# A change to a kernel

A Trainium2 kernel in Tile. Each change is traced through the code before it is run; then its result is given, and at the end why.

## The inputs

From the reference program:

~~~python
D_MODEL = 1024
BATCH = 1
SEQ = 1024
DEPTH = 1
DEC_BATCH = 8
DEC_SEQ = 4
PAST_LEN = 8192
PAGE_SIZE = 128
N_META = 16
CHUNK = 64
BR_WIDTH = 512
N_BRANCH = 4
GLA_HEADS = 4
GLA_DK = 64
GLA_DV = BR_WIDTH // GLA_HEADS
GLA_LOWRANK = 16
GLA_GATE_NORM = 16.0
HG_HEADS = 4
HG_EXPAND = BR_WIDTH // HG_HEADS
HG_DV = BR_WIDTH // HG_HEADS
ML_HEADS = 4
ML_DH = BR_WIDTH // ML_HEADS
CONV_WIDTH = 31
CONV_CH = BR_WIDTH
EPS = 1e-6
LB_FLOOR = 1e-30
IN_SPLITS = (
    GLA_HEADS * GLA_DK, GLA_HEADS * GLA_DK, BR_WIDTH, GLA_LOWRANK, BR_WIDTH,
    HG_HEADS * HG_EXPAND, HG_HEADS * HG_EXPAND, HG_HEADS * HG_DV, BR_WIDTH,
    BR_WIDTH, BR_WIDTH, BR_WIDTH, ML_HEADS, ML_HEADS, BR_WIDTH, BR_WIDTH,
    CONV_CH, CONV_CH, BR_WIDTH,
    N_BRANCH * D_MODEL,
)
D_IN = sum(IN_SPLITS)
kernel_name = "hybrid_gla_hgrn2_mlstm_conformer_step"
_first_inputs = setup_inputs
_narrow_inputs = setup_inputs
~~~

The reference program's inputs, by name, type and shape:

~~~text
x_prompt: float32 [1, 1024, 1024]
x_sample: float32 [8, 4, 1024]
state_gla: float32 [1, 8, 4, 64, 128]
state_hgrn: float32 [1, 8, 4, 128, 128]
state_mlstm_C: float32 [1, 8, 4, 128, 128]
state_mlstm_n: float32 [1, 8, 4, 128]
state_mlstm_m: float32 [1, 8, 4]
state_conv: float32 [1, 8, 30, 512]
meta_tokens: float32 [16, 1024]
norm_w: float32 [1, 1024]
w_in: float32 [1, 1024, 11800]
gla_wgk2: float32 [1, 16, 256]
gla_bgk: float32 [1, 256]
gla_norm: float32 [1, 128]
hg_lb_logits: float32 [1, 512]
hg_norm: float32 [1, 128]
ml_bi: float32 [1, 4]
ml_bf: float32 [1, 4]
ml_norm: float32 [1, 512]
conv_w: float32 [1, 31, 512]
conv_b: float32 [1, 512]
conv_ln_g: float32 [1, 512]
conv_ln_b: float32 [1, 512]
w_branch: float32 [1, 4, 512, 1024]
w_out: float32 [1, 1024, 1024]
final_norm: float32 [1024]
~~~

## The kernel

This version passes the check below. Parts that the changes do not touch are left out, as marked.

~~~python
from contextlib import ExitStack
import numpy as np
import concourse.bass as bass
import concourse.tile as tile
import concourse.bacc as bacc
from concourse import mybir
from concourse.bass_utils import run_bass_kernel_spmd as _run
from concourse._compat import with_exitstack
from concourse.masks import make_identity
F32 = mybir.dt.float32
F32R = mybir.dt.float32r
I32 = mybir.dt.int32
U8 = mybir.dt.uint8
AF = mybir.ActivationFunctionType
ALU = mybir.AluOpType
AX = mybir.AxisListType
PSUM = bass.MemoryType.PSUM
DRAM = bass.MemoryType.DRAM
NM, NPR, NSEQ, NDEC = 16, 1024, 8, 4
NP = NM + NPR
NT = NP + NSEQ * NDEC
NY = NT - NM
D = 1024
P = 128
EPS = 1e-6
BIG = 1.0e30
KD = D // P
OFF = {}
# ... lines 29 to 35 left out
DIN = _o
GA = [(0, 358), (358, 358), (716, 356)]
GY = [(16, 352), (368, 352), (720, 352)]
HT = NT // 2
HS = HT // 2
KH = KD // 2
NDIR = 4
LEVELS = [1, 2, 4, 8, 16, 32, 64]
TAIL = NT - NPR
PK = {}
# ... lines 46 to 50 left out
NPK = _o
def _level_span(h):
    return NT if h <= 2 else (NP if h <= 8 else NPR)
@with_exitstack
def trunk(ctx, tc, hx, w_in, w_sm, w_br, w_out, pk, wgk2, mlb, fnorm, s_gla, s_hg, s_c, s_n, s_m, s_cv,
# ... lines 56 to 58 left out
    V, S, G, T, DMA = nc.vector, nc.scalar, nc.gpsimd, nc.tensor, nc.sync
    cst = ctx.enter_context(tc.tile_pool(name="cst", bufs=1))
    dr = ctx.enter_context(tc.tile_pool(name="dr", bufs=1, space=DRAM))
    pools, opened = {}, {}
    def open_pool(name, **kw):
        opened[name] = tc.tile_pool(name=name, reuse_waits="tile", **kw)
        pools[name] = opened[name].__enter__()
        return pools[name]
    def close_pools(*names):
        for n in names:
            opened.pop(n).__exit__(None, None, None)
    def acc_tile(name="acc"):
        return pools["pa"].tile([P, 512], F32, name=name, tag="acc")
# ... lines 72 to 74 left out
    def const(name, shape, src, dt=F32):
        t = cst.tile(shape, dt, name=name, tag=name)
        DMA.dma_start(t, src)
        return t
    S.preload_act_table_set("natural_log_exp_and_others")
    ident = cst.tile([P, P], F32, name="ident", tag="ident")
    make_identity(nc, ident)
    ones = cst.tile([P, 1], F32, name="ones", tag="ones")
    G.memset(ones, 1.0)
    onesb = cst.tile([P, 2], F32, name="onesb", tag="onesb")
# ... lines 85 to 87 left out
    mhalf = cst.tile([P, 1], F32, name="mhalf", tag="mhalf")
    G.memset(mhalf, -0.5)
    pkt = const("pkt", [P, NPK], pk)
    def col(name, i=0):
        return pkt[:, PK[name][0] + i:PK[name][0] + i + 1]
    def mmt(name):
        return pools["pm"].tile([P, 512], F32, name=name, tag="mm")
    def rsqrt(v, r0=0):
        G.tensor_tensor(v, v, mhalf[r0:r0 + v.shape[0], 0:1].broadcast_to(list(v.shape)), ALU.pow)
        return v
    zscr = dr.tile([16, P, NY], F32, name="zscr", tag="zscr")
    rscr = dr.tile([16, NT], F32, name="rscr", tag="rscr")
    fscr = dr.tile([2, P, NT], F32, name="fscr", tag="fscr")
    gscr = dr.tile([32, P, NY], F32, name="gscr", tag="gscr")
    cscr = dr.tile([4, P, NY], F32, name="cscr", tag="cscr")
    xscr = dr.tile([2, P, KH, HT], F32, name="xscr", tag="xscr")
    sscr = dr.tile([16, P, NY], F32, name="sscr", tag="sscr")
    yscr = dr.tile([4, P, NY], F32, name="yscr", tag="yscr")
    def load_raw(src, c0, kd=KD):
        raw = pools["wp"].tile([P, KD, P], F32, name="wraw", tag="wraw")
        src = src if c0 is None else src[:, c0:c0 + P].rearrange("(k p) m -> p k m", p=P)
        DMA.dma_start(raw[:, :kd], src)
        return raw
    def split_w(raw, kd=KD, E=None, pool="wp"):
        hi = pools[pool].tile([P, KD, P], F32R, name="wh", tag="wh", bufs=2)
        lo = pools[pool].tile([P, KD, P], F32R, name="wl", tag="wl", bufs=2)
        S.activation(hi[:, :kd], raw[:, :kd], AF.Copy)
        (E or G).tensor_tensor(lo[:, :kd], raw[:, :kd], hi[:, :kd], ALU.subtract)
        return hi, lo
    def load_w(src, c0, kd=KD):
        return split_w(load_raw(src, c0, kd), kd)
    xp = open_pool("xp", bufs=1, side="right")
    xh = xp.tile([P, KD, NT], F32R, name="xh", tag="xh")
    xl = xp.tile([P, KD, NT], F32R, name="xl", tag="xl")
    with tc.tile_pool(name="x0", bufs=9, side="right", reuse_waits="tile") as x0:
        hs = []
        def load_h(i):
            n = min(P, NT - i * P)
            h = x0.tile([P, D], F32, name="h", tag="h")
            DMA.dma_start(h[:n], hx[i * P:i * P + n, :])
            hs.append((h, n))
        for i0 in (0, 3, 6):
            for i in range(i0, i0 + 3):
                load_h(i)
                h, n = hs[i]
                ss = x0.tile([P, 1], F32, name="ss", tag="ss", bufs=9)
                sq = x0.tile([P, D], F32, name="sq", tag="sq", bufs=1)
# ... lines 135 to 152 left out
    def mm3(ps, wh, wl, ah, al, kd, order=None):
        for i, k in enumerate(order or range(kd)):
            T.matmul(ps, wh(k), ah(k), start=(i == 0), stop=False)
            T.matmul(ps, wh(k), al(k), start=False, stop=False)
            T.matmul(ps, wl(k), ah(k), start=False, stop=(i == kd - 1))
    def proj_w(hi, lo, groups, evac):
        for t0, n in groups:
            ps = acc_tile()
            mm3(ps[:, :n], lambda k: hi[:, k, :], lambda k: lo[:, k, :],
                lambda k: xh[:, k, t0:t0 + n], lambda k: xl[:, k, t0:t0 + n], KD)
            evac(ps[:, :n], t0, n)
    def proj(sec, i, groups, evac):
        hi, lo = load_w(w_in, OFF[sec] + i * P)
        proj_w(hi, lo, groups, evac)
    xs = {}
    UW = 30 + NP
    STB = {"p1": 2, "u2": 2, "p5": 1, "u3": 2, "g11": 2, "sg": 2}
    def gtl(tag, shape, bufs=1, name=None, dt=F32):
        return pools["gph"].tile(shape, dt, name=name or tag, tag=tag, bufs=bufs)
    def stt(tag, name=None):
        return gtl(tag, [P, HT], STB[tag], name)
    def gate_direct(j, late=None, w=None, tmp=None):
        def ev(ps, t0, n):
            if late is not None:
                S.activation(late[:, t0 - NM:t0 - NM + n], ps, AF.Sigmoid)
                return
            g = (tmp() if tmp else stt("g11", "gd"))[:, :n]
            S.activation(g, ps, AF.Sigmoid)
            DMA.dma_start(gscr[j, :, t0 - NM:t0 - NM + n], g)
        proj_w(*(w or load_w(w_in, OFF["gate"] + j * P)), GY, ev)
    def combine_x():
        pool = open_pool("xs", bufs=1, side="right")
        sh = pool.tile([P, 3, KH, HT], F32R, name="sh", tag="sh")
        sl = pool.tile([P, 3, KH, HT], F32R, name="sl", tag="sl")
        for i, t in enumerate((xh, xl)):
            DMA.dma_start(xscr[i], t[:, 0:KH, HT:].bitcast(F32))
        s1 = [gtl("u", [P, 2, HT], name="s1a"), gtl("y", [P, 2, HT], name="s1b")]
        def put(dh, dl, r):
            S.activation(dh, r, AF.Copy)
            V.tensor_tensor(dl, r, dh, ALU.subtract)
        for k in range(KH):
# ... lines 194 to 201 left out
            for i, r in enumerate((r11, r21, r12)):
                put(sh[:, i, k], sl[:, i, k], r)
        for k in range(KH):
            put(xh[:, k, HT:], xl[:, k, HT:], s1[k // 2][:, k % 2])
        a = lambda k0, t0: (xh[:, k0:k0 + KH, t0:t0 + HT], xl[:, k0:k0 + KH, t0:t0 + HT])
        xs.update(a11=a(0, 0), a12=a(KH, 0), a22=a(KH, HT), s1=a(0, HT), s2=(sh[:, 0], sl[:, 0]),
                  s3=(sh[:, 1], sl[:, 1]), s4=(sh[:, 2], sl[:, 2]))
    def pair(c0, c1, c11, c12, c22, c21):
        wp = pools["gph"]
        r0, r1 = load_raw(w_in, c0), load_raw(w_in, c1)
        b11, b21, b12, b22 = r0[:, :KH], r0[:, KH:], r1[:, :KH], r1[:, KH:]
        w1 = split_w(r0)
        ta = wp.tile([P, KD, P], F32, name="ta", tag="tt", bufs=2)
# ... lines 215 to 218 left out
        tb = wp.tile([P, KD, P], F32, name="tb", tag="tt", bufs=2)
# ... lines 220 to 224 left out
        ps = lambda tag: [pools["ps"].tile([P, 512], F32, name="s" + tag, tag="a" if tag == "a" else "r",
                                           bufs=2 if tag == "a" else 5)[:, :HS] for _ in range(2)]
        def prod(w, o, x, s, out, start, stop):
            xa, xb = (t[:, :, s * HS:(s + 1) * HS] for t in xs[x])
            for k in range(KH):
                wh, wl = w[0][:, o + k], w[1][:, o + k]
                T.matmul(out, wh, xa[:, k], start=start and k == 0, stop=False, skip_group_check=True)
                T.matmul(out, wh, xb[:, k], start=False, stop=False, skip_group_check=True)
                T.matmul(out, wl, xa[:, k], start=False, stop=stop and k == KH - 1, skip_group_check=True)
        h = lambda t, s: t[:, s * HS:(s + 1) * HS]
        a, b, c = ps("a"), ps("b"), ps("c")
        p1, u2 = stt("p1"), stt("u2")
        for s in range(2):
            prod(w1, 0, "a11", s, a[s], True, True)
            S.activation(h(p1, s), a[s], AF.Copy)
        for s in range(2):
            prod(w2, KH, "s2", s, b[s], True, True)
            V.tensor_tensor(h(u2, s), h(p1, s), b[s], ALU.add)
        p5, u3 = stt("p5"), stt("u3")
        for s in range(2):
            prod(w2, 0, "s1", s, c[s], True, True)
            S.activation(h(p5, s), c[s], AF.Copy)
        for s in range(2):
            prod(w1, KH, "a12", s, a[s], False, True)
            c11(s, a[s])
        d = ps("d")
        for s in range(2):
            prod(w3, 0, "s3", s, d[s], True, True)
            S.activation(h(u3, s), d[s], AF.Copy)
        V.tensor_tensor(u3, u3, p5, ALU.add)
        V.tensor_tensor(u3, u3, u2, ALU.add)
        c22(u3)
        for s in range(2):
            prod(w4, 0, "s4", s, c[s], False, True)
            V.tensor_tensor(h(p1, s), h(u2, s), c[s], ALU.add)
        c12(p1)
        for s in range(2):
            prod(w3, KH, "a22", s, d[s], False, True)
            V.tensor_tensor(h(u2, s), h(u2, s), d[s], ALU.add)
        c21(u2)
    def pair_to(sec, i, dst, func, times=False, base=0):
        g11 = stt("g11")
        o = OFF[sec] + i * P
        i += base
        def c11(s, ps):
            g = g11[:, s * HS:(s + 1) * HS]
            S.activation(g, ps, func)
            if times:
                V.tensor_tensor(g, ps, g, ALU.mult)
            if s == 1:
                DMA.dma_start(dst[i, :, 0:HT - NM], g11[:, NM:])
        def rest(j, second):
            def ev(t):
                if times:
                    sg = stt("sg")
                    S.activation(sg, t, func)
                    V.tensor_tensor(t, t, sg, ALU.mult)
                elif func != AF.Copy:
                    S.activation(t, t, func)
                if second:
                    DMA.dma_start(dst[j, :, HT - NM:], t)
                else:
                    DMA.dma_start(dst[j, :, 0:HT - NM], t[:, NM:])
            return ev
        pair(o, o + P, c11, rest(i + 1, False), rest(i + 1, True), rest(i, True))
    def conv_pair(i):
        u = gtl("u", [P, UW + NSEQ * 34])
        us = u[:, UW:].rearrange("p (s x) -> p s x", x=34)
        G.memset(u[:, 0:30], 0.0)
        def c11(s, ps):
            S.activation(u[:, 30 + s * HS:30 + (s + 1) * HS], ps, AF.Sigmoid)
        def c12(t):
            V.tensor_tensor(u[:, 30:30 + HT], t, u[:, 30:30 + HT], ALU.mult)
        held = []
        def c21(t):
            S.activation(t, t, AF.Sigmoid)
            m = NP - HT
            V.tensor_tensor(u[:, 30 + HT:UW], held[0][:, :m], t[:, :m], ALU.mult)
            x3 = lambda v: v[:, m:].rearrange("p (s j) -> p s j", j=NDEC)
            V.tensor_tensor(us[:, :, 30:34], x3(held[0]), x3(t), ALU.mult)
        pair(OFF["cb"] + i * P, OFF["ca"] + i * P, c11, c12, held.append, c21)
        return u, us
    def conv_taps(i, u, us):
# ... lines 308 to 310 left out
        ps = mmt("cvp")
        for a in range(2):
            T.transpose(ps[:, 120 * a:120 * a + 120], cvT[:, a], ident[:120, :120])
        S.activation(us[:, :, 0:30], ps[:, :240].rearrange("p (s j) -> p s j", j=30), AF.Copy)
        y = gtl("y", [P, NY])
        w = lambda j: col("conv_w", i * 31 + j)
# ... lines 317 to 319 left out
        pr = tc.cur_priority
        tc.cur_priority = pr + 700
        win = y[:, :NDEC * NSEQ * 31].rearrange("p (t s j) -> p t s j", s=NSEQ, j=31)
        for t in range(NDEC):
            V.tensor_tensor(win[:, t], us[:, :, t:t + 31], w31.unsqueeze(1).broadcast_to([P, NSEQ, 31]), ALU.mult)
        V.tensor_reduce(ysm, win, AX.X, ALU.add)
        V.tensor_scalar(y[:, NPR:], y[:, NPR:], col("conv_b", i), None, ALU.add)
        V.tensor_scalar(ymain, u[:, NM:NM + NPR], w(0), col("conv_b", i), ALU.mult, ALU.add)
        for j in range(1, 31):
            V.scalar_tensor_tensor(ymain, u[:, NM + j:NM + j + NPR], w(j), ymain, ALU.mult, ALU.add)
        DMA.dma_start(yscr[i], y)
        tc.cur_priority = pr
    def conv_states(i, u, us):
        cvs = gtl("cvT", [120, 2, P], name="cvs")
        cvo = stt("sg", "cvo")[:30, :P]
        cs = gtl("cs", [P, NSEQ, 30])
        G.tensor_copy(cs, us[:, :, 4:34])
        ps = mmt("cvo")
        T.transpose(ps[:30, 2 * P:3 * P], u[:, UW - 30:UW], ident)
        for a in range(2):
            T.transpose(ps[:120, a * P:(a + 1) * P], cs[:, 4 * a:4 * a + 4, :].rearrange("p s j -> p (s j)"), ident)
        S.activation(cvo, ps[:30, 2 * P:3 * P], AF.Copy)
        S.activation(cvs, ps[:120, :2 * P].rearrange("p (a c) -> p a c", a=2), AF.Copy)
        DMA.dma_start(p_cv[:, i * P:(i + 1) * P], cvo)
        for a in range(2):
            DMA.dma_start(o_cv[4 * a:4 * a + 4, :, i * P:(i + 1) * P].rearrange("b j c -> (b j) c"), cvs[:, a])
    def small():
        shi, slo = load_w(w_sm, None)
        glr = gtl("glr", [96, NT], dt=F32R)
        G.memset(glr.bitcast(F32), 0.0)
        mlbt = cst.tile([8, 1], F32, name="mlbt", tag="mlbt")
        DMA.dma_start(mlbt, mlb)
        wgr = stt("sg", "wgr")[:16, :256]
        DMA.dma_start(wgr, wgk2)
        wg = gtl("cvT", [96, 256], name="wg", dt=F32R)
        G.memset(wg.bitcast(F32), 0.0)
        V.tensor_copy(wg[0:16], wgr)
        V.tensor_copy(wg[64:80], wgr)
        V.tensor_tensor(wg[32:48], wgr, wg[0:16], ALU.subtract)
        def ev(ps, t0, n):
            g3 = [glr[r:r + 16, t0:t0 + n] for r in (0, 32, 64)]
            S.activation(g3[0], ps[0:16], AF.Copy)
            S.activation(g3[1], ps[0:16], AF.Copy)
            V.tensor_tensor(g3[2], ps[0:16], g3[0], ALU.subtract)
            gl8 = stt("sg", "gl8")[:8, :n]
            S.activation(gl8, ps[32:40], AF.Identity, bias=mlbt)
            DMA.dma_start(rscr[8:16, t0:t0 + n], gl8)
        proj_w(shi, slo, GA, ev)
        for p in range(2):
            for t0, n in GA:
                ps = mmt("gps")
                T.matmul(ps[:, :n], wg[:, p * P:(p + 1) * P], glr[:, t0:t0 + n], start=True, stop=True)
                gx = stt("sg", "gx")[:, :n]
                V.tensor_scalar(gx, ps[:, :n], col("bgk", p), None, ALU.add)
                DMA.dma_start(fscr[p, :, t0:t0 + n], gx)
    open_pool("gph", bufs=1)
    gate_direct(0, w=w0)
    gate_direct(1)
    small()
    for j in range(2, NDIR):
        gate_direct(j)
    combine_x()
    close_pools("pm", "pa")
    open_pool("ps", bufs=2, space=PSUM)
    open_pool("pm", bufs=1, space=PSUM)
    LATE = (8, 9)
    NFILL = 16
    fill = list(range(32 - NFILL, 32))
    todo = [("gate", i, gscr, AF.Sigmoid) for i in range(NDIR, 32 - NFILL, 2) if i not in LATE]
    todo += [("cg", i, cscr, AF.Copy) for i in (0, 2)]
    todo += [(sec, i, sscr, AF.Sigmoid, sec != "mo", 4 * n) for n, sec in ((3, "mo"), (0, "gg"), (1, "hg"), (2, "mg"))
             for i in (0, 2)]
    for i in range(4):
        cu = conv_pair(i)
        pair_to(*todo.pop(0))
        conv_taps(i, *cu)
        pair_to(*todo.pop(0))
        conv_states(i, *cu)
        pair_to(*todo.pop(0))
    for t in todo:
        pair_to(*t)
    for i, t in enumerate((xh, xl)):
        DMA.dma_start(t[:, 0:KH, HT:].bitcast(F32), xscr[i])
    close_pools("xs", "gph", "pm", "ps")
    open_pool("pa", bufs=3, space=PSUM)
    open_pool("pt", bufs=2, space=PSUM)
    open_pool("pm", bufs=3, space=PSUM)
    mx = open_pool("mx", bufs=1)
    lvf = mx.tile([P, 9, 129], F32, name="lvf", tag="vt", bufs=4).rearrange("p a b -> p (a b)")
    lvm = cst.tile([P, 640], U8, name="lvm", tag="lvm")
    lvmt = cst.tile([TAIL, 168], U8, name="lvmt", tag="lvmt")
    DMA.dma_start(lvf[:, 0:640], c_lvl)
    DMA.dma_start(lvf[:TAIL, 640:808], c_lvt)
    V.tensor_copy(lvm, lvf[:, 0:640])
    V.tensor_copy(lvmt, lvf[:TAIL, 640:808])
    lvl = lvm[:, 0:448].rearrange("p (a b) -> p a b", a=7)
    lvt = lvmt[:, 0:96].rearrange("p (a b) -> p a b", a=4)
    neg = const("neg", [P, P], c_neg)
    negt = const("negt", [TAIL, TAIL], c_negt)
    vmask = const("vmask", [96, 2 * NSEQ], c_vm)
    nmask = cst.tile([96, NSEQ], F32R, name="nmask", tag="nmask")
    V.tensor_copy(nmask, vmask[:, NSEQ:])
    lbt = cst.tile([P, 4, 4], F32, name="lbt", tag="lbt")
    lg = pkt[:, PK["lb"][0]:PK["lb"][1]]
    e0, lbA, oml, kb = lbt[:, 0], lbt[:, 1], lbt[:, 2], lbt[:, 3]
    V.tensor_tensor(e0, lg, lg, ALU.subtract)
    S.activation(e0, e0, AF.Exp)
    V.reciprocal(kb, e0)
    V.tensor_tensor(e0, e0, kb, ALU.mult)
    V.tensor_tensor(e0, e0, e0, ALU.subtract)
    V.tensor_scalar(lbA, e0, 1e-30, None, ALU.max)
    V.tensor_scalar(oml, e0, -1.0, 1.0, ALU.mult, ALU.add)
    V.tensor_tensor(kb, lbA, e0, ALU.subtract)
    attb, att8b = [], []
    for i in range(2):
        t = mx.tile([P, 8, P], F32, name=f"att{i}", tag=f"att{i}")
        G.memset(t, 0.0)
        attb.append(t)
        t = mx.tile([TAIL, TAIL], F32, name=f"att8{i}", tag=f"att8{i}")
        G.memset(t, 0.0)
        att8b.append(t)
    WT = 64 + TAIL
    qblk2 = mx.tile([P, (NSEQ + 1) * WT], F32, name="qblk", tag="qblk")
    G.memset(qblk2, 0.0)
    qblkb = [qblk2[:, 0:480], qblk2[:, 480:960]]
    cnt = {"att": 0}
    def nxt(lst, key):
        cnt[key] += 1
        return lst[cnt[key] % len(lst)]
    def tl(tag, shape=None, bufs=None, name=None):
        return mx.tile(shape or [P, NT], F32, name=name or tag, tag=tag, bufs=bufs)
    QUADS = [(0, 4), (4, 8), (8, 9)]
    def csz(c):
        return min(P, NT - c * P)
    def to_tok(src, dst, pool=False):
        for c0, c1 in QUADS:
            ps = acc_tile("tta") if pool else mmt("tt")
            n = csz(c0)
            for c in range(c0, c1):
                T.transpose(ps[:n, (c - c0) * P:(c - c0 + 1) * P], src[:, c * P:c * P + n], ident)
            S.activation(dst[:n, c0:c1, 0:P], ps[:n, :(c1 - c0) * P].rearrange("p (c d) -> p c d", d=P), AF.Copy)
    def silu_evac(dst, off=0):
        def ev(ps, t0, n):
            d = dst[:, t0 - off:t0 - off + n]
            S.activation(d, ps, AF.Sigmoid)
            V.tensor_tensor(d, ps, d, ALU.mult)
        return ev
    def copy_evac(dst, scale=1.0):
        def ev(ps, t0, n):
            S.activation(dst[:, t0:t0 + n], ps, AF.Copy, scale=scale)
        return ev
    def split3(x, lo, tag, bufs, ps, w=None):
        d = mx.tile([96, P], F32R, name=tag, tag=tag, bufs=bufs)
        T.transpose(ps[:96, :P], x.rearrange("p a b -> p (a b)"), ident)
        r = slice(32 * lo, 32 * lo + 32)
        if w is None:
            S.activation(d, ps[:96, :P], AF.Copy)
            V.tensor_tensor(d[r], ps[r, :P], d[r], ALU.subtract)
        else:
            S.activation(d, ps[:96, :P], AF.Identity, scale=w)
            V.scalar_tensor_tensor(d[r], ps[r, :P], w[r], d[r], ALU.mult, ALU.subtract)
        return d
    def to_tok_v(src, dst):
        sv = src.rearrange("p (c t) -> p c t", t=P)
        for b in range(4):
            m = 9 if b < 2 else 8
            for i in range(4):
                V.transpose(dst[32 * b:32 * b + 32, 0:m, 32 * i:32 * i + 32],
                            sv[32 * i:32 * i + 32, 0:m, 32 * b:32 * b + 32])
    def vtok(sec, i, ones_col=False):
        vf = tl("vf", [P, 9 * P], 1)
        G.memset(vf[:, NT:NT + 16], 0.0)
        x9 = tl("x9", [P, 3, NT - NP], 1)
        def ev(ps, t0, n):
            S.activation(vf[:, t0:t0 + n], ps, AF.Copy)
            if t0 + n == NT:
                S.activation(x9, ps[:, NP - t0:].unsqueeze(1).broadcast_to([P, 3, NT - NP]), AF.Copy)
        proj(sec, i, GA, ev)
        vt = tl("vt", [P, 9, 129], 4)
        (to_tok_v(vf, vt) if ones_col else to_tok(vf, vt, True))
        v9 = split3(x9, 1, "v9", 4, acc_tile("v9p"))
        if ones_col:
            G.memset(vt[:, :, 128:129], 1.0)
        return vt, v9
    def levels(qv, nh, k, f):
        tot = tl("tot", [P, 1072], 1)
        atts = [(nxt(attb, "att"), att8b[cnt["att"] % 2]) for _ in range(nh)]
        rw = P // nh
        tots = [f]
        o = 0
        for h in LEVELS:
            nb = _level_span(h) // (2 * h)
            pv = tots[-1][:, :2 * nb].rearrange("p (b two) -> p b two", two=2)
            nx = tot[:, o:o + nb]
            V.tensor_tensor(nx, pv[:, :, 0], pv[:, :, 1], ALU.mult)
            tots.append(nx)
            o += nb
        for li, h in enumerate(LEVELS):
            pair = nh == 1 and h == 1
            na = 2 if nh == 1 and h == 2 else nh
            w = (TAIL if h <= 2 else NM) if h <= 8 else 0
            top = nh == 1 and h == 64
            half = nh == 1 and h == 32
            rows = 64 if top else P
            def moving(t0, n):
                if pair:
                    return qv[:, 0, t0:t0 + n]
                return qv[:, 0:na, t0:t0 + n].rearrange("p a (b two h) -> p a b two h", two=2, h=h)[:, :, :, 1, :]
            def out(t, n):
                return t[:, :n] if pair else t[:, :na * (n // 2)].rearrange("p (a b h) -> p a b h", a=na, h=h)
            for g in range(2):
                ps = pools["pt"].tile([P, 4, P], F32, name="lv", tag="lv")
                for c in range(4):
                    t0 = (g * 4 + c) * P
                    if half:
                        for b in (0, 64):
                            T.matmul(ps[b:b + 32, c, 0:32], k[:, t0 + b:t0 + b + 32], qv[:, 0, t0 + b + 32:t0 + b + 64],
                                     start=True, stop=True)
                    else:
                        T.matmul(out(ps[:rows, c], P), k[:, t0:t0 + rows], moving(t0, P), start=True, stop=True)
                tl_ = g == 1 and h <= 8
                if tl_:
                    pst = mmt("lvt")
                    T.matmul(out(pst[:w], w), k[:, NPR:NPR + w], moving(NPR, w), start=True, stop=True)
                s0, s1 = (0, NPR // 2) if g == 0 else (NPR // 2, _level_span(h))
                nb = (s1 - s0) // (2 * h)
                kv = k[:, s0:s1].rearrange("p (b two h) -> p b two h", two=2, h=h)
                pv = tots[li][:, s0 // h:s1 // h].rearrange("p (b two) -> p b two", two=2)
                for i in range(nh):
                    r = slice(i * rw, (i + 1) * rw)
                    qx = qv[r, i, s0:s1].rearrange("p (b two h) -> p b two h", two=2, h=h)
                    if pair:
                        V.tensor_tensor(qx[:, :, :, 0], qx[:, :, :, 0], pv[r, :, 0:1].broadcast_to([rw, nb, 2]), ALU.mult)
                    else:
                        V.tensor_tensor(qx[:, :, 1], qx[:, :, 1], pv[r, :, 0:1].broadcast_to([rw, nb, h]), ALU.mult)
                V.tensor_tensor(kv[:, :, 0, :], kv[:, :, 0, :], pv[:, :, 1:2].broadcast_to([P, nb, h]), ALU.mult)
                def put(dst, src, mask, n, np_, nc4, i, diag):
                    if pair:
                        d = dst[:np_]
                        m = mask[:np_, :n]
                        x = src[:np_, :, :n]
                        m = m.unsqueeze(1).broadcast_to([np_, nc4, n])
                    elif diag:
                        d = dst[:np_].rearrange("p c (b two) -> p c b two", two=2)[:, :, :, 1]
                        m = mask[:np_, :n // 2].unsqueeze(1).broadcast_to([np_, nc4, n // 2])
                        x = src[:np_, :, n // 2:n]
                    else:
                        d = dst[:np_].rearrange("p c (b two h) -> p c b two h", two=2, h=h)[:, :, :, 1, :]
                        m = mask[:np_, :n // 2].rearrange("p (b h) -> p b h", h=h).unsqueeze(1)
                        m = m.broadcast_to([np_, nc4, n // 2 // h, h])
                        x = src[:np_, :, i * (n // 2):(i + 1) * (n // 2)].rearrange("p c (b h) -> p c b h", h=h)
                    V.copy_predicated(d, m, x)
                for i, (att, att8) in enumerate(atts):
                    d = att[:, g * 4:g * 4 + 4]
                    if half:
                        for b in (0, 64):
                            V.tensor_copy(d[b:b + 32, :, b + 32:b + 64], ps[b:b + 32, :, 0:32])
                        continue
                    put(d, ps, lvm[:, 448:576] if pair else lvl[:, li], P, rows, 4, i, False)
                    if tl_:
                        put(att8[:, :w].unsqueeze(1), pst.unsqueeze(1), lvmt[:, 96:144] if pair else lvt[:, li], w, w, 1, i, False)
                if nh == 1 and h == 2:
                    put(atts[0][0][:, g * 4:g * 4 + 4], ps, lvm[:, 576:640], P, P, 4, 0, True)
                    if tl_:
                        put(atts[0][1].unsqueeze(1), pst.unsqueeze(1), lvmt[:, 144:168], w, w, 1, 0, True)
        return atts, tots[7], tots[4], tots[2]
    def qblk_for(q, i):
        qb = qblkb[i]
        dst = qb[:, 64:64 + 8 * 52].rearrange("p (s x) -> p s x", x=52)[:, :, 0:4]
        G.tensor_copy(dst, q[:, NP:NT].rearrange("p (s j) -> p s j", j=NDEC))
        G.tensor_copy(qb[:, 0:NM], q[:, NPR:NP])
        return lambda s: qb[:, s * TAIL:(s + 1) * TAIL]
    def qblk_both(qv):
        for i in range(2):
            r = slice(64 * i, 64 * i + 64)
            c = WT + 64 * i + NM
            for s in range(NSEQ):
                e = c + s * (WT + NDEC)
                G.tensor_copy(qblk2[r, e:e + NDEC], qv[r, i, NP + s * NDEC:NP + (s + 1) * NDEC])
            G.tensor_copy(qblk2[r, 64 * i:64 * i + NM], qv[r, i, NPR:NP])
        return lambda s: qblk2[:, s * WT:(s + 1) * WT]
    def vblk_for(v9, s0, s1):
        n = s1 - s0
        vb = mx.tile([96, 4, P], F32R, name="vb", tag="vb", bufs=2)[:, :n]
        V.tensor_tensor(vb, v9.unsqueeze(1).broadcast_to([96, n, P]),
                        vmask[:, s0:s1].unsqueeze(2).broadcast_to([96, n, P]), ALU.mult)
        return vb
    def z_out(o, rstd, nw, gate, zi, mu=None):
        if mu is not None:
            for c in range(9):
                n = csz(c)
                V.tensor_scalar(o[:n, c], o[:n, c], mu[:n, c:c + 1], rstd[:n, c:c + 1], ALU.add, ALU.mult)
        else:
            for a in (0, 4):
                V.tensor_tensor(o[:, a:a + 4], o[:, a:a + 4], rstd[:, a:a + 4].unsqueeze(2).broadcast_to([P, 4, P]),
                                ALU.mult)
            V.tensor_scalar(o[:TAIL, 8], o[:TAIL, 8], rstd[:TAIL, 8:9], None, ALU.mult)
        for c0, c1 in QUADS:
            n = csz(c0)
            ps = mmt("zt")
            for c in range(c0, c1):
                T.transpose(ps[:, (c - c0) * P:(c - c0) * P + n], o[:n, c, :], ident[:n, :n])
            a = NM if c0 == 0 else 0
            e = (c1 - c0 - 1) * P + n
            t0 = c0 * P + a - NM
            V.scalar_tensor_tensor(gate[:, t0:t0 + e - a], ps[:, a:e], nw, gate[:, t0:t0 + e - a], ALU.mult, ALU.mult)
        DMA.dma_start(zscr[zi], gate)
    def rms(os, epss):
        n = len(os)
        sq = tl("sall", [P, 9, P], 1, name="sq")
        ms = tl("ms", [P, 18], 1)
        G.memset(ms, 1.0)
        for i, o in enumerate(os):
            for a in (0, 4):
                S.activation(sq[:, a:a + 4], o[:, a:a + 4], AF.Square)
                V.tensor_reduce(ms[:, 9 * i + a:9 * i + a + 4], sq[:, a:a + 4], AX.X, ALU.add)
            S.activation(sq[:TAIL, 8], o[:TAIL, 8], AF.Square, accum_out=ms[:TAIL, 9 * i + 8:9 * i + 9])
        ms = ms[:, :9 * n]
        V.tensor_scalar(ms, ms, 1.0 / P, EPS * epss, ALU.mult, ALU.add)
        return rsqrt(ms)
    def filler():
        gate_direct(fill.pop(0), tmp=lambda: tl("gd", [P, 352], 1))
    def linear_unit(uid, qv, nh, k, f, prod, vts, s0, epss, finish, pout, sout):
        rw = P // nh
        if nh == 2:
            ps = mmt("dg")
            for c in range(9):
                n = csz(c)
                T.matmul(ps[:n, 2 * c:2 * c + 2], prod[:, c * P:c * P + n], onesb, start=True, stop=True)
            dg = tl("dg", [P, 18], 2)
            V.tensor_copy(dg[:, 0:16], ps[:, 0:16])
            V.tensor_copy(dg[:TAIL, 16:18], ps[:TAIL, 16:18])
            dgv = dg.rearrange("p (c a) -> p c a", a=2)
        atts, tot128, tot16, tot4 = levels(qv, nh, k, f)
        for _ in range(3 - nh):
            filler()
        kt = tl("kt", [P, 9, P], 1)
        to_tok(k, kt)
        xk = tl("xk", [P, 3, NT - NP], 1)
        V.tensor_copy(xk, k[:, NP:NT].unsqueeze(1).broadcast_to([P, 3, NT - NP]))
        k9 = split3(xk, 2, "k9", 1, mmt("k9p"))
        sall = tl("sall", [P, 9, P], 1)
        for c0, c1 in QUADS:
            n = csz(c0) if c0 < 8 else NM
            ps = mmt("ds")
            for c in range(c0, c1):
                for i, (vt, _) in enumerate(vts):
                    r = slice(i * rw, (i + 1) * rw)
                    T.matmul(ps[r, (c - c0) * P:(c - c0 + 1) * P], kt[:n, c, r], vt[:n, c, 0:P], start=True, stop=True)
            for c in range(c0, c1):
                dsp = ps[:, (c - c0) * P:(c - c0 + 1) * P]
                if c == 0:
                    V.tensor_copy(sall[:, 0], dsp)
                else:
                    sc = tot128[:, c:c + 1] if c < 8 else tot16[:, 64:65]
                    V.scalar_tensor_tensor(sall[:, c], sall[:, c - 1], sc, dsp, ALU.mult, ALU.add)
        pout(sall[:, 8])
        outs = []
        for hi_, ((vt, _), (att, att8)) in enumerate(zip(vts, atts)):
            o = tl("o", [P, 9, P], 2)
            if nh == 2:
                G.tensor_tensor(o[:, 0:8], vt[:, 0:8, 0:P], dgv[:, 0:8, hi_:hi_ + 1].broadcast_to([P, 8, P]), ALU.mult)
                G.tensor_tensor(o[:TAIL, 8], vt[:TAIL, 8, 0:P], dgv[:TAIL, 8, hi_:hi_ + 1].broadcast_to([TAIL, P]), ALU.mult)
            qh = qv[:, hi_]
            for c0, c1 in QUADS[:2]:
                ps = mmt("op")
                for c in range(c0, c1):
                    op = ps[:, (c - c0) * P:(c - c0 + 1) * P]
                    T.matmul(op, att[:, c, :], vt[:, c, 0:P], start=True, stop=(c == 0))
                    if c > 0:
                        T.matmul(op, qh[:, c * P:(c + 1) * P], sall[:, c - 1], start=False, stop=True)
                pv = ps.rearrange("p (c d) -> p c d", d=P)
                if nh == 2:
                    V.tensor_tensor(o[:, c0:c1], o[:, c0:c1], pv, ALU.add)
                else:
                    S.activation(o[:, c0:c1], pv, AF.Copy)
            outs.append(o)
        ps = mmt("op")[:, :P]
        qb = qblk_both(qv) if nh == 2 else qblk_for(qv[:, 0], uid % 2)
        w = WT if nh == 2 else TAIL
        for s in range(1, NSEQ + 2):
            s %= NSEQ + 1
            T.matmul(ps[:w], qb(s), s0[:, s - 1] if s else sall[:, 7], start=(s == 1), stop=False)
        for hi_, ((vt, _), (_, att8)) in enumerate(zip(vts, atts)):
            T.matmul(ps[64 * hi_:64 * hi_ + TAIL], att8, vt[:TAIL, 8, 0:P], start=False, stop=True)
        for hi_, o in enumerate(outs):
            pv = ps[64 * hi_:64 * hi_ + TAIL]
            if nh == 2:
                V.tensor_tensor(o[:TAIL, 8], o[:TAIL, 8], pv, ALU.add)
            else:
                S.activation(o[:TAIL, 8], pv, AF.Copy)
        rs = rms(outs, epss)
        for hi_, o in enumerate(outs):
# ... lines 713 to 721 left out
    def gla_unit(p):
# ... lines 723 to 728 left out
        S.activation(f, f, AF.Exp, scale=1.0 / 16.0)
# ... lines 730 to 732 left out
        def ev(ps, t0, n):
            V.tensor_tensor(prod[:, t0:t0 + n], ps, k[:, t0:t0 + n], ALU.mult)
            for i, r in ((0, slice(0, 64)), (1, slice(64, 128))):
                V.tensor_tensor(qg[r, i, t0:t0 + n], ps[r], f[r, t0:t0 + n], ALU.mult)
# ... lines 737 to 741 left out
        for i in range(2):
            g = tl("gt", [P, NY], 2)
            DMA.dma_start(g, sscr[2 * p + i])
            gates.append(g)
        s0 = tl("s0", [P, NSEQ, 129], 1)[:, :, 0:P]
        DMA.dma_start(s0, s_gla[:, 2 * p:2 * p + 2].rearrange("b h k v -> (h k) b v"))
# ... lines 748 to 754 left out
        def evf(ps, t0, n):
            S.activation(f[:, t0:t0 + n], ps, AF.Sigmoid)
            S.activation(k[:, t0:t0 + n], ps, AF.Sigmoid, scale=-1.0)
            V.tensor_scalar(f[:, t0:t0 + n], f[:, t0:t0 + n], oml[:, h:h + 1], lbA[:, h:h + 1], ALU.mult, ALU.add)
            V.tensor_scalar(k[:, t0:t0 + n], k[:, t0:t0 + n], oml[:, h:h + 1], kb[:, h:h + 1], ALU.mult, ALU.subtract)
# ... lines 760 to 774 left out
    cols = cst.tile([P, 9, 12], F32, name="cols", tag="cols")
    cols9 = cst.tile([96, 4], F32, name="cols9", tag="cols9")
    def row(name, tag="vt", n=4):
        return tl(tag, [P, 9, 129], n, name=name).rearrange("p a b -> p (a b)")[:, :NT]
    def logsig(x, ab):
        V.scalar_tensor_tensor(ab, x, -1.0, x, ALU.mult, ALU.min)
        S.activation(ab, ab, AF.Exp)
        S.activation(ab, ab, AF.Ln, bias=1.0)
        V.scalar_tensor_tensor(x, x, 0.0, ab, ALU.min, ALU.subtract)
    def ml_rows():
# ... lines 785 to 800 left out
        V.tensor_tensor(tmp8, first(lf), m0, ALU.add)
        V.tensor_tensor(first(ig), first(ig), tmp8, ALU.max)
        G.memset(first(lf), -BIG)
        m = segm
        V.tensor_tensor_scan(m, lf, ig, 0.0, ALU.add, ALU.max)
        V.tensor_tensor(b, b, m, ALU.subtract)
        u, w = lf, ig
# ... lines 808 to 824 left out
    def ml_cols(ct):
        for c in range(9):
            n = min(P, NT - c * P)
            ps = mmt("cps")
            T.transpose(ps[:n, :96], ct[:96, c * P:c * P + n], ident[:96, :96])
            V.tensor_copy(cols[:n, c, :].rearrange("p (a b) -> p a b", b=4),
                          ps[:n, :96].rearrange("p (a b) -> p a b", b=32)[:, :, 0:4])
        ps = mmt("cps")
        x = tl("xk", [96, 3, NT - NP], 1)
        G.tensor_copy(x, ct[:96, NP:NT].unsqueeze(1).broadcast_to([96, 3, NT - NP]))
        T.transpose(ps[:96, :96], x.rearrange("p a b -> p (a b)"), ident[:96, :96])
        V.tensor_copy(cols9, ps[:96, 32:36])
    nT = cst.tile([P, 36], F32, name="nT", tag="nT")
    n0T = cst.tile([P, 32], F32, name="n0T", tag="n0T")
    def ml_n0():
        r = tl("n0", [32, P], 1)
        DMA.dma_start(r, s_n.rearrange("b h k -> (b h) k"))
        ps = mmt("n0p")
        T.transpose(ps[:, :32], r, ident[:32, :32])
        V.tensor_copy(n0T, ps[:, :32])
    def ml_unit(h):
# ... lines 846 to 880 left out
        ps = mmt("spt")
# ... lines 882 to 909 left out
        for a in range(0, 9, 3):
            ps = mmt("hp")
            for c in range(a, a + 3):
                n = csz(c)
                op = ps[:n, (c - a) * 129:(c - a + 1) * 129]
                if c < 8:
                    T.matmul(op, sd[:, c, :], vt[:, c, :], start=True, stop=(c == 0))
                    if c > 0:
                        T.matmul(op, q[:, c * P:(c + 1) * P], call[:, c - 1], start=False, stop=True)
                else:
                    T.matmul(op, dmt, vt[:n, 8, :], start=True, stop=False)
                    qb = qblk_for(q, h % 2)
                    for s in range(NSEQ + 1):
                        T.matmul(op, qb(s), c0t[:, s - 1] if s else call[:, 7], start=False, stop=(s == NSEQ))
            for n, c1, c2 in ((P, a, min(a + 3, 8)), (TAIL, 8, a + 3)):
                if c1 >= c2:
                    continue
                pv = ps[:n, (c1 - a) * 129:(c2 - a) * 129].rearrange("p (c d) -> p c d", d=129)
                V.tensor_tensor(rd[:n, c1:c2], pv[:, :, P], cols[:n, c1:c2, 8 + h], ALU.max)
                V.scalar_tensor_tensor(rd[:n, c1:c2], pv[:, :, P], -1.0, rd[:n, c1:c2], ALU.mult, ALU.max)
                V.reciprocal(rd[:n, c1:c2], rd[:n, c1:c2])
                for c in range(c1, c2):
# ... lines 932 to 937 left out
        ps = mmt("sdn")[:, :NSEQ]
        T.matmul(ps, k9, nmask, start=True, stop=True)
# ... lines 940 to 956 left out
    def ml_nout():
        ps = mmt("nps")
        T.transpose(ps[:36, :P], nT, ident)
        r = tl("n0", [36, P], 1, name="nout")
        V.tensor_copy(r, ps[:36, :P])
        DMA.dma_start(p_n, r[0:4])
        DMA.dma_start(o_n.rearrange("b h k -> (b h) k"), r[4:36])
# ... lines 964 to 982 left out
    mixed = [mxp.tile([P, NY], F32, name=f"mix{j}", tag=f"mix{j}") for j in range(8)]
    def ztl(tag, bufs, name=None, dt=F32):
        return zp.tile([P, NY], dt, name=name or tag, tag=tag, bufs=bufs)
    def wx(name, dt=F32):
        return mxp.tile([P, NY], dt, name=name, tag="wx", bufs=4)
    def conv_norm(c):
# ... lines 989 to 993 left out
        ps = mmt("yt")
# ... lines 995 to 998 left out
        mu, vc = mxp.tile([P, 1], F32, name="mu", tag="mu", bufs=2), mxp.tile([P, 1], F32, name="vc", tag="vc", bufs=2)
        S.activation(yt[:n], ps[:n], AF.Copy, accum_out=mu[:n])
        V.tensor_scalar(mu[:n], mu[:n], 1.0 / 512, None, ALU.mult)
        V.tensor_scalar(yt[:n], yt[:n], mu[:n], None, ALU.subtract)
# ... lines 1003 to 1006 left out
        ps = mmt("yb")
# ... lines 1008 to 1017 left out
    def load_z(b):
        zs = []
        for k in range(4):
            zr = ztl("zr", 2)
            DMA.dma_start(zr, zscr[4 * b + k])
            if b in (0, 3):
                zh, zl = (zq.tile([P, NY], F32R, name=t, tag=t, bufs=4) for t in ("zh", "zl"))
            else:
                zh, zl = ztl("zh", 5, dt=F32R), ztl("zl", 5, dt=F32R)
            S.activation(zh, zr, AF.Copy)
            V.tensor_tensor(zl, zr, zh, ALU.subtract)
            zs.append((zh, zl))
        return zs
    def branch(b, j, zs, gt, first):
        bh, bl = load_w(w_br[b * 512:(b + 1) * 512], j * P, 4)
        for t0, n in GY:
            t0 -= NM
            ps = acc_tile()
            mm3(ps[:, :n], lambda k: bh[:, k, :], lambda k: bl[:, k, :],
                lambda k: zs[k][0][:, t0:t0 + n], lambda k: zs[k][1][:, t0:t0 + n], 4)
            if first:
                V.tensor_tensor(mixed[j][:, t0:t0 + n], ps[:, :n], gt[:, t0:t0 + n], ALU.mult)
            else:
                V.tensor_tensor(gt[:, t0:t0 + n], ps[:, :n], gt[:, t0:t0 + n], ALU.mult)
                G.tensor_tensor(mixed[j][:, t0:t0 + n], mixed[j][:, t0:t0 + n], gt[:, t0:t0 + n], ALU.add)
    woh, wol = {}, {}
    def split_wo(k):
        r = ztl("zr", 2, "wor")[:, :D]
        DMA.dma_start(r, w_out[k * P:(k + 1) * P, :])
        if k < 5:
            h_, l_ = ztl("zh", 5, "woh", F32R), ztl("zl", 5, "wol", F32R)
        elif k == 7:
            h_, l_ = ztl("gt", 3, "woh", F32R), ztl("gt", 3, "wol", F32R)
        else:
            h_, l_ = wx("woh", F32R), wx("wol", F32R)
        S.activation(h_[:, :D], r, AF.Copy)
        V.tensor_tensor(l_[:, :D], r, h_[:, :D], ALU.subtract)
        woh[k], wol[k] = [h_[:, :512], h_[:, 512:D]], [l_[:, :512], l_[:, 512:D]]
# ... lines 1056 to 1058 left out
    for b in order:
# ... lines 1060 to 1066 left out
        for j in range(8):
            if b == 1:
                conv_norm(j)
            elif b == 0 and j == 0:
                conv_norm(8)
            gt = late.get(b * 8 + j) or ztl("gt", 3)
            if b * 8 + j not in late:
                DMA.dma_start(gt, gscr[b * 8 + j])
            branch(b, j, zs, gt, b == 1)
            if b == 3 and j < 7:
                split_wo(j)
            if j == (1 if b == 1 else 0) and b != 3:
                znext = load_z(order[order.index(b) + 1])
        if b != 3:
# ... lines 1081 to 1085 left out
    for j in range(8):
        h_ = mp.tile([P, NY + NY - NPR], F32R, name="mh", tag=f"mh{j}")
        l_ = mp.tile([P, NPR], F32R, name="mlo", tag=f"ml{j}")
        S.activation(h_[:, :NY], mixed[j], AF.Copy)
        V.tensor_tensor(l_, mixed[j][:, :NPR], h_[:, :NPR], ALU.subtract)
        V.tensor_tensor(h_[:, NY:], mixed[j][:, NPR:], h_[:, NPR:NY], ALU.subtract)
        mh.append(h_)
        ml.append(l_)
    fn = mxp.tile([P, NY], F32, name="fn", tag="mix0")[:, :D]
    DMA.dma_start(fn, fnorm.broadcast_to([P, D]))
    for i in range(9):
        t0 = i * P
        n = min(P, NY - t0)
        h = mxp.tile([P, NY], F32, name="hres", tag=f"mix{1 + i % 3}")[:n, :D]
        DMA.dma_start(h, hx[NM + t0:NM + t0 + n, :])
        sq = mxp.tile([P, NY], F32, name="sqo", tag=f"mix{4 + i % 2}")[:n, :D]
        ss = mxp.tile([P, 2], F32, name="sso", tag="sso", bufs=2)[:n]
        for q in range(2):
# ... lines 1104 to 1108 left out
            else:
                for w in (woh, wol):
                    for k in range(8):
                        T.matmul(ps[:2 * n], mh[k][:, t0:t0 + 2 * n], w[k][q], start=(w is woh and k == 0),
                                 stop=(w is wol and k == 7))
                V.tensor_tensor(hq, hq, ps[n:2 * n], ALU.add)
            V.tensor_tensor(hq, hq, ps[:n], ALU.add)
# ... lines 1116 to 1121 left out
        for c in (slice(0, D),) if i < 8 else (slice(0, 512), slice(512, D)):
            V.scalar_tensor_tensor(h[:, c], h[:, c], rs, fn[:n, c], ALU.mult, ALU.mult)
            DMA.dma_start(dst[:, c], h[:, c])
    close_pools("mp", "mxp", "zp", "wp", "pm", "pt", "pa")
def _consts():
    s = np.arange(P)
    lvl = np.zeros((P, 7, 64), np.float32)
    lvt = np.zeros((TAIL, 4, 24), np.float32)
    def pair(n):
        t = np.arange(n)
        odd = t.reshape(-1, 2)[:, 1]
        m1 = t[:, None] == (t - t % 2)[None]
        m1 |= (t[:, None] == t[None]) & (t % 2 == 0)[None]
        return np.concatenate([m1, t[:, None] == odd[None]], axis=1).astype(np.float32)
    seg = np.concatenate([np.zeros(16, int), 1 + np.arange(32) // 4])
    for i, h in enumerate(LEVELS):
        t = np.arange(P).reshape(-1, 2, h)[:, 1, :].reshape(-1)
        lvl[:, i, :] = (s[:, None] // (2 * h) == t[None] // (2 * h)) & (s[:, None] % (2 * h) < h)
        if h <= 8:
            w = TAIL if h <= 2 else NM
# ... lines 1142 to 1154 left out
    vm = np.concatenate([vm, vm & (r // 32 != 1)], axis=1).astype(np.float32)
    lvl = np.concatenate([lvl.reshape(P, -1), pair(P)], axis=1)
    lvt = np.concatenate([lvt.reshape(TAIL, -1), pair(TAIL)], axis=1)
    return lvl, lvt, neg, negt, segm, vm
def kernel(**inputs):
    a = {k: np.asarray(v) for k, v in inputs.items()}
    def pcol(v):
        v = v.reshape(-1)
        return v.reshape(-1, P).T
# ... lines 1164 to 1168 left out
    mlb = np.concatenate([a["ml_bi"][0], a["ml_bf"][0]]).reshape(8, 1)
    lvl, lvt, neg, negt, segm, vm = _consts()
    w_sm = np.zeros((P, KD, P), np.float32)
    for c0, sec, w in ((0, "glr", 16), (32, "mi", 4), (36, "mf", 4)):
        w_sm[:, :, c0:c0 + w] = a["w_in"][0][:, OFF[sec]:OFF[sec] + w].reshape(KD, P, w).transpose(1, 0, 2)
    arrays = [("hx", hx), ("w_in", a["w_in"][0]), ("w_sm", w_sm), ("w_br", a["w_branch"][0].reshape(2048, D)),
# ... lines 1175 to 1177 left out
              ("s_n", a["state_mlstm_n"][0]), ("s_m", a["state_mlstm_m"][0]), ("s_cv", a["state_conv"][0]),
              ("c_lvl", lvl), ("c_lvt", lvt), ("c_neg", neg), ("c_negt", negt), ("c_seg", segm), ("c_vm", vm)]
    arrays = [(n, np.ascontiguousarray(v)) for n, v in arrays]
    outs = [("yp", (NPR, D)), ("ys", (32, D)), ("p_gla", (4, 64, 128)), ("p_hg", (4, 128, 128)),
            ("p_c", (4, 128, 128)), ("p_n", (4, 128)), ("p_m", (1, 4)), ("p_cv", (30, 512)),
            ("o_gla", (8, 4, 64, 128)), ("o_hg", (8, 4, 128, 128)), ("o_c", (8, 4, 128, 128)),
            ("o_n", (8, 4, 128)), ("o_m", (8, 4)), ("o_cv", (8, 30, 512))]
    nc = bacc.Bacc("TRN2", target_bir_lowering=False, num_devices=1)
    args = [nc.dram_tensor(n, v.shape, mybir.dt.from_np(v.dtype), kind="ExternalInput").ap() for n, v in arrays]
    args += [nc.dram_tensor(n, s, F32, kind="ExternalOutput").ap() for n, s in outs]
# ... lines 1188 to 1197 left out
~~~

## The check

Each version is built for the chip and then run in the instruction-level simulator with its race detector on. The run must end, and the outputs must be finite and agree with the reference within bounds. A version can fail by a data race, a semaphore race, a deadlock, NaN or inf, wrong values, a read of memory that it has not written, or a refusal by the build. The simulator fills memory that was never written with NaN and refuses most reads of bytes that still belong to an earlier tile. Tile gives a tile its slot at its first write; tiles of one tag take their slots in the order in which the code first writes them, while other ready work may be reordered; a deadlock over slots is found when the kernel is built. The race detector takes semaphore waits and drains, with what follows from them, as order. Queue order serves between TensorE's matmuls and transposes, except in the row-tile case below; on another engine it does not order a compute instruction's write after an earlier compute instruction's read, whatever the distance. It also counts as data races, when nothing orders them, two engines on one PSUM bank and 32-partition quadrant, reads included; two matmuls from different row tiles of one tiling mode into one bank and quadrant; and two Pool instructions in which different Q7 cores both read or both write the same 16 partitions, the cores being counted from each operand's start partition. A wait on an engine's compute instruction covers its earlier compute instructions. Most reads of SBUF or PSUM bytes last written under another tensor's name are refused, padding included.

## Change 1, to the kernel above

~~~diff
--- before.py
+++ after.py
@@ -518,9 +518,8 @@
             pair = nh == 1 and h == 1
             na = 2 if nh == 1 and h == 2 else nh
             w = (TAIL if h <= 2 else NM) if h <= 8 else 0
-            top = nh == 1 and h == 64
-            half = nh == 1 and h == 32
-            rows = 64 if top else P
+            step = max(2 * h, 32)
+            rows = h if h >= 16 else 32
             def moving(t0, n):
                 if pair:
                     return qv[:, 0, t0:t0 + n]
@@ -530,13 +529,14 @@
             for g in range(2):
                 ps = pools["pt"].tile([P, 4, P], F32, name="lv", tag="lv")
                 for c in range(4):
-                    t0 = (g * 4 + c) * P
-                    if half:
-                        for b in (0, 64):
-                            T.matmul(ps[b:b + 32, c, 0:32], k[:, t0 + b:t0 + b + 32], qv[:, 0, t0 + b + 32:t0 + b + 64],
-                                     start=True, stop=True)
-                    else:
-                        T.matmul(out(ps[:rows, c], P), k[:, t0:t0 + rows], moving(t0, P), start=True, stop=True)
+                    for b in range(0, P, step):
+                        t0 = (g * 4 + c) * P + b
+                        if pair:
+                            d = ps[b:b + rows, c, b:b + step]
+                        else:
+                            d = ps[b:b + rows, c, :na * 64].rearrange("p (a x) -> p a x", a=na)
+                            d = d[:, :, b // 2:(b + step) // 2].rearrange("p a (b h) -> p a b h", h=h)
+                        T.matmul(d, k[:, t0:t0 + rows], moving(t0, step), start=True, stop=True, skip_group_check=True)
                 tl_ = g == 1 and h <= 8
                 if tl_:
                     pst = mmt("lvt")
@@ -571,11 +571,12 @@
                     V.copy_predicated(d, m, x)
                 for i, (att, att8) in enumerate(atts):
                     d = att[:, g * 4:g * 4 + 4]
-                    if half:
-                        for b in (0, 64):
-                            V.tensor_copy(d[b:b + 32, :, b + 32:b + 64], ps[b:b + 32, :, 0:32])
+                    if h >= 32:
+                        for b in range(0, P, step):
+                            x = i * 64 + b // 2
+                            S.activation(d[b:b + h, :, b + h:b + 2 * h], ps[b:b + h, :, x:x + h], AF.Copy)
                         continue
-                    put(d, ps, lvm[:, 448:576] if pair else lvl[:, li], P, rows, 4, i, False)
+                    put(d, ps, lvm[:, 448:576] if pair else lvl[:, li], P, P, 4, i, False)
                     if tl_:
                         put(att8[:, :w].unsqueeze(1), pst.unsqueeze(1), lvmt[:, 96:144] if pair else lvt[:, li], w, w, 1, i, False)
                 if nh == 1 and h == 2:
~~~

### Trace

1. The diff, hunk by hunk.
- Hunk 1: `top` and `half` go; `step = max(2 * h, 32)` and `rows = h if h >= 16 else 32` come in. These set the shapes of the level matmuls.
- Hunk 2: one matmul per chunk `c` becomes one per diagonal block `b`, into the "lv" tile `ps` ([P, 4, P] fp32, 2 KiB, one bank, pool "pt" with bufs=2), partitions `b:b + rows`, a column slice only.
- Hunk 3: for `h >= 32`, ScalarE copies blocks from `ps` into `att`; for `h < 32`, `put` is called with `np_ = P` instead of `rows`.

2. Values per level.
- h=1, 2, 4, 8: step 32, rows 32, b = 0, 32, 64, 96.
- h=16: step 32, rows 16, b = 0, 32, 64, 96.
- h=32: step 64, rows 32, b = 0, 64.
- h=64: step 128, rows 64, b = 0.

`gla_unit` calls with two heads by the look of `qg[r, i, ...]` for i in 0, 1; the call lines and the order of the units are left out, so both nh=2 and nh=1 are traced.

3. Are the matmul operands legal? The stationary operand `k[:, t0:t0 + rows]` has 128 partitions and 16, 32 or 64 columns. The output starts at partition b, always 0, 32, 64 or 96. The Trainium skill, "TensorE: Matmul & The Clock Gate", states that the output's start partition picks the column tile at 0/32/64/96, and reports a 4×4 packing measured. All operands start at SBUF partition 0 with K=128, so there is a single row tile. Each output lies inside one bank. The same page mentions a fault at quadrant 3 in its XBUS table, so a refusal at b=96 is a small open risk.

4. Do the shapes match? Take nh=2, h=1, na=2, c=0, b=32: `d = ps[32:64, 0, :128]` as (a=2, x=64), then `[:, :, 16:32]` as (b=16, h=1). `moving(t0, 32)` gives `qv[:, 0:2, t0:t0+32]` as (a=2, b=16, two, h=1), odd half, shape [128, 2, 16, 1]. Both sides have 32 elements. For h=64, nh=2: `d` is `[0:64]` × (2, 0:64), and moving is (2, 1, 64); 128 elements each. For `pair`: `ps[b:b+32, c, b:b+32]` against `qv[:, 0, t0:t0+32]`. The counts agree at every level.

5. Do repeated `start=True` matmuls in one bank damage each other? The Trainium skill, "PSUM — Partial Sum Buffer", states that the first-matmul flag clears written-bits and leaves data alone. Every matmul here has `start=True, stop=True` and overwrites, and none accumulates. Blocks written earlier keep their data, so the values in the diagonal blocks stand.

6. Which bytes of `ps` are written? Per chunk c, run by hand.
- nh=2, h=1: b=0 writes partitions 0:32, columns 0:16 and 64:80. b=32 writes 32:64, columns 16:32 and 80:96. b=64 writes 64:96, columns 32:48 and 96:112. b=96 writes 96:128, columns 48:64 and 112:128. That is 32 of 128 columns per partition.
- nh=1, h=1 (`pair`): partitions b:b+32, columns b:b+32 only.
- h=16, nh=1: partitions b:b+16, columns b/2:b/2+16; partitions 16:32, 48:64, 80:96 and 112:128 receive nothing.

The removed line `T.matmul(out(ps[:rows, c], P), k[:, t0:t0 + rows], moving(t0, P), ...)` wrote all 128 partitions and all `na * 64` columns (128 for `pair`) at these levels.

7. Which bytes does `put` read? The call is `put(d, ps, ..., P, P, 4, i, False)`, so n=128 and np_=128.
- Non-pair: `x = src[:np_, :, i * (n // 2):(i + 1) * (n // 2)]`, i.e. 128 partitions × 4 chunks × columns 0:64 for i=0 and 64:128 for i=1.
- Pair: `x = src[:np_, :, :n]`, the whole tile.
- Diagonal put at h=2: `x = src[:np_, :, n // 2:n]`, columns 64:128 on all partitions.

For nh=2, h=1, g=0, i=0, partition 0 is read at columns 0:64 while only 0:16 were written under this tile. Partition 32 is read at 0:64 with only 16:32 written. For nh=1 partition 0 is read at 0:128 with only 0:32 written.

8. Does the mask close this? `V.copy_predicated(d, m, x)` stores only where the mask is set. In `_consts`, `lvl` is set where `s // (2 * h) == t // (2 * h)` and `s % (2 * h) < h`. For 2h ≤ 32 this lies inside one 32-block, and for h=16 inside rows b:b+16, exactly the written region. `pair(P)` sets positions with s and t in the same pair of tokens, also inside a block. No unwritten value would be stored into `att`. The mask limits the writes, however; the source access pattern `x` names the full rectangle. Those bytes of the bank were either never written or last written under another tile: the "a"/"r"/"mm" tiles of pools "ps" and "pm" closed before `open_pool("pt", ...)`, or an earlier "lv" tile. The check refuses most reads of bytes last written under another tensor's name, padding included. No memset or other writer of `ps` lies between `pools["pt"].tile(...)` and `put`. The suspicion leads to a refused read at the first level of the first `levels` call, g=0.

9. The new ScalarE copies. h=32, i=1, b=64: x = 64 + 32 = 96, read `ps[64:96, :, 96:128]`; the matmul wrote partitions 64:96, a=1, columns 32:64 of that half, i.e. 96:128. Destination `d[64:96, :, 96:128]` is the odd half of block 64:128. h=64, i=0: read `ps[0:64, :, 0:64]`, written in full; destination `d[0:64, :, 64:128]`. These reads are covered. ScalarE may read PSUM and writes fp32 into SBUF `att`.

10. Ordering around the copies. At h ≥ 32 VectorE no longer touches `ps`: `tl_` needs h ≤ 8 and the diagonal put needs h == 2. TensorE writes and ScalarE reads share the bank, and Tile serializes two engines on one bank of a tile. `att` now has VectorE and ScalarE writers on disjoint elements, tracked through the tile before `T.matmul(op, att[:, c, :], ...)`. The removed VectorE copies carried only tile dependencies that the ScalarE copies now carry. Pools and tags are unchanged, so no space or slot count moves.

11. Weighing. The read in steps 7 and 8 occurs on every schedule, in the first `put` of the first unit, before any h ≥ 32 copy. A build refusal over b=96 or 16-row outputs would come earlier but no printed line or rule makes it likely. Should the simulator read only masked positions, the values would be right and the version would pass. The forecast is a refused read of PSUM bytes not written under the current "lv" tile.

Verdict before the run: it reads memory that it has not written, or goes out of bounds (chance of passing: 17 in 100).

### Result

The version read memory that it had not written, or went out of bounds.

~~~text
RuntimeError: Attempt to read data for psum tensor lv_5921 (id: 219) accessed memory that's potentially conflicting with
  - xt_245 (line 94, id: 16)
  - gps_616 (line 94, id: 35)
  - sd_5465 (line 225, id: 205)
~~~

## Trying a fix

Steps 6 to 8 found this fault: `put` reads all of `ps`, here lv_5921, outside the diagonal blocks. Those bytes belong to xt_245 and gps_616, made by `mmt` at line 94, and sd_5465, line 225. The predicated reads must shrink to each written block, the h == 2 diagonal included.

~~~diff
--- before.py
+++ after.py
@@ -577,9 +577,21 @@
                             S.activation(d[b:b + h, :, b + h:b + 2 * h], ps[b:b + h, :, x:x + h], AF.Copy)
                         continue
-                    put(d, ps, lvm[:, 448:576] if pair else lvl[:, li], P, P, 4, i, False)
+                    for b in range(0, P, step):
+                        r = slice(b, b + rows)
+                        if pair:
+                            put(d[r, :, b:b + step], ps[r, :, b:b + step], lvm[r, 448 + b:448 + b + step],
+                                step, rows, 4, 0, False)
+                        else:
+                            x = i * 64 + b // 2
+                            put(d[r, :, b:b + step], ps[r, :, x:x + step // 2], lvl[r, li, b // 2:(b + step) // 2],
+                                step, rows, 4, 0, False)
                     if tl_:
                         put(att8[:, :w].unsqueeze(1), pst.unsqueeze(1), lvmt[:, 96:144] if pair else lvt[:, li], w, w, 1, i, False)
                 if nh == 1 and h == 2:
-                    put(atts[0][0][:, g * 4:g * 4 + 4], ps, lvm[:, 576:640], P, P, 4, 0, True)
+                    for b in range(0, P, step):
+                        r = slice(b, b + rows)
+                        x = 64 + b // 2 - step // 2
+                        put(atts[0][0][r, g * 4:g * 4 + 4, b:b + step], ps[r, :, x:x + step],
+                            lvm[r, 576 + b // 2:576 + (b + step) // 2], step, rows, 4, 0, True)
                     if tl_:
                         put(atts[0][1].unsqueeze(1), pst.unsqueeze(1), lvmt[:, 144:168], w, w, 1, 0, True)
~~~

Each predicated copy now names exactly the rows and columns that its block's matmul wrote; the masks are zero elsewhere, so `att` gets the same values. Mask, source and destination start at the same partition. No slot or space total moves, but the main-tile copies for h below 32 become four per former call. The risks are an index slip in the column offsets and a later fault around the ScalarE copies that the refusal hid; both look small. Chance of passing: 86 in 100.

The patched version passed the check.

The run confirms that the block-wise reads pass; the calls that set nh are left out, so that the level-2 diagonal, which needs nh=1, ran with them is inferred. The patched version was not run on a chip. The patch cures the fault: unwritten bytes are no longer read, and both parts of the change stay. It gives up the single call: four smaller copies replace it below level 32. "`put` reads all of `ps`" is too wide: outside `pair`, a call names 64 of each chunk's 128 columns. "names exactly the rows and columns" is false at `na` = 2: a copy names 16 of the 32 written.

## Why change 1 failed

The rule that decides the case is the check's: most reads of bytes last written under another tensor's name are refused, and the whole source pattern of `V.copy_predicated(d, m, x)` counts as read, whatever the mask. Before the change the matmul into `out(ps[:rows, c], P)` wrote the whole rectangle that the same `put` named. Going by the code, stale bytes would not have reached `att`, because the masks are set only inside written blocks.

The trace in hindsight. Steps 6 to 8 decided it, and they hold. Step 1 is wrong in one case that does not bear on the fault: with nh=1 at h=32 the old code already issued two matmuls per chunk, `for b in (0, 64)`. Step 2 rested on left-out call lines for nh and traced both values. The result settles two doubts, from steps 3 and 11. The build accepts outputs at b=96 and 16-row outputs. The simulator does not read only the masked positions. The patched version keeps the block-wise matmuls and the ScalarE copies of step 9, and passes with them.

To carry over. When one full-tile matmul into a freshly allocated PSUM tile is replaced by block-wise matmuls, compare the written blocks with the whole source pattern of every later reader, `copy_predicated` included.
